# A change to a kernel

A Trainium2 kernel in raw Bass. Each change is traced through the code before it is run; then its result is given, and at the end why.

## The inputs

From the reference program:

~~~python
D_MODEL = 1024
BATCH = 1
SEQ = 256
DEPTH = 2
M_HEADS = 4
M_QK = 64
M_V = 128
M_WIDTH = M_HEADS * M_V
CONV_W = 4
A_HEADS = 8
A_HEAD_DIM = 64
A_WIDTH = A_HEADS * A_HEAD_DIM
Q_RANK = 256
KV_RANK = 128
IDX_HEADS = 8
IDX_DIM = 64
TOPK_MAX = 256
R_HEADS = 4
R_QK = 128
R_V = 128
R_WIDTH = R_HEADS * R_V
CHUNK = 128
Q_BLOCK = 128
N_BUCKETS = 32
MAX_DISTANCE = 128
ROPE_BASE = 10000.0
EPS = 1e-6
D_FF = -(((-8 * D_MODEL) // 3) // 256) * 256
IN_SPLITS = (M_HEADS * M_QK, M_HEADS * M_QK, M_WIDTH, M_HEADS, M_HEADS, M_WIDTH,
             Q_RANK, IDX_DIM, IDX_HEADS, KV_RANK,
             R_HEADS * R_QK, R_HEADS * R_QK, R_WIDTH, R_WIDTH,
             D_MODEL, D_MODEL, D_MODEL)
D_IN = sum(IN_SPLITS)
DEPTH_2 = 1
F32 = jnp.float32
PLE_DIM = 256
A_WIDTH_2 = A_HEADS * A_HEAD_DIM
MOBA_BLOCK = 256
MOBA_TOPK = 3
MOBA_QCHUNK = 16
SSD_D_INNER = D_MODEL
SSD_HEAD_DIM = 64
SSD_HEADS = SSD_D_INNER // SSD_HEAD_DIM
SSD_GROUPS = 2
SSD_D_STATE = 128
SSD_CONV = 4
def setup_inputs(seed=0):
    out = dict(first_inputs(seed))
    for name, value in second_inputs(seed + 1).items():
        if name != "x":
            out[name + "_2"] = value
    return out
def setup_inputs(seed=0):
    import zlib
    import numpy as np
    out = dict(_drawn_inputs(seed))
    spreads = {}
    factors = {'m_ibias': 64.0,
     'm_norm_g': 2.814,
     'a_kvnorm_g': 2.682,
     'd_skip_2': 9.285,
     'ssd_norm_g_2': 3.303,
     'b_rg_2': 14.205,
     'b_re_2': 19.499,
     'final_norm_g_2': 8.099,
     'conv_b_2': 2.892,
     'ffn_norm_g_2': 3.348}
    for name, (base, spread) in spreads.items():
        noise = np.random.default_rng([zlib.crc32(name.encode()), seed]).standard_normal(out[name].shape)
        drawn = base * np.exp(spread * noise) if base else spread * noise
        out[name] = jnp.asarray(drawn.astype(out[name].dtype))
    for name, factor in factors.items():
        out[name] = (out[name] * factor).astype(out[name].dtype)
    return out
~~~

## The kernel

This version passes the check below. Parts that the changes do not touch are left out, as marked.

~~~python
import math
from contextlib import ExitStack, contextmanager
import numpy as np
import concourse.bass as bass
from concourse import mybir
F32 = mybir.dt.float32
F32R = mybir.dt.float32r
ALU = mybir.AluOpType
ACT = mybir.ActivationFunctionType
AX = mybir.AxisListType
P = 128
SEQ = 256
TT = SEQ // P
D = 1024
# ... lines 15 to 18 left out
QC = 512
# ... lines 20 to 24 left out
TOPK = 64
# ... lines 26 to 37 left out
C_ID, C_MASK, C_QMASK, C_RET = 0, 128, 384, 512
# ... lines 39 to 41 left out
(S_N1, S_N2, S_NS, S_CW, S_CB, S_DTB, S_AL, S_DS, S_BR, S_SW, S_G1, S_END) = (
# ... lines 43 to 45 left out
        self.sem, self.reg, self.n = sem, 0, 0
# ... lines 47 to 51 left out
class Chain(Count):
    def __init__(self, sem, eng):
        super().__init__(sem)
        self.eng = eng
    def __call__(self, ins):
        ins.then_inc(self.sem, 1)
        self.eng.wait_ge(self.sem, self.up())
@contextmanager
def repeat(eng, name, trips, counts, per):
    with eng.Fori(0, trips) as i:
        saved = [(c, c.reg, c.n) for c in counts]
        for k, c in enumerate(counts):
# ... lines 64 to 69 left out
def program(nc, stream, const, small_in, x_in, onehot, relb, scratch, alibi, gains, p_in, out, per):
    ctx = ExitStack()
    with ctx:
        def sb(name, shape, dt=F32):
            return ctx.enter_context(nc.sbuf_tensor(name, shape, dt))
        def sem(name):
            return ctx.enter_context(nc.semaphore(name))
        raw = sb("raw", [P, RING, QK * QC])
        w_hi = sb("w_hi", [P, RING, QK * QC], F32R)
        w_lo = sb("w_lo", [P, RING, QK * QC], F32R)
        cst = sb("cst", [P, C_END])
        ident = cst[:, C_ID:C_ID + P]
# ... lines 82 to 86 left out
        small = sb("small", [P, L_END])
        x = sb("x", [P, TT, D])
        hT = sb("hT", [P, 2, KT, SEQ], F32R)
        xn = sb("xn", [P, TT, D])
        bias = sb("bias", [P, HEADS_A, WIN])
        mixT = sb("mixT", [P, 3, 2, 4, SEQ], F32R)
        heT = mixT[:, 0].rearrange("p a k t -> p (a k t)")[:, 0:2 * QK * SEQ].rearrange("p (a k t) -> p a k t", a=2, k=QK)
        logits = sb("logits", [P, HEADS_A, WIN])
        gates = sb("gates", [P, 2, TT, D])
# ... lines 96 to 101 stand in the diff
        rows2 = sb("rows2", [16, 2, SEQ])
        def ar(at, *shape):
            n = int(np.prod(shape))
            v = arena[:, at:at + n]
            if len(shape) == 2:
                return v.rearrange("p (a b) -> p a b", b=shape[1])
            if len(shape) == 3:
                return v.rearrange("p (a b c) -> p a b c", b=shape[1], c=shape[2])
            if len(shape) == 4:
                return v.rearrange("p (a b c d) -> p a b c d", b=shape[1], c=shape[2], d=shape[3])
            return v
# ... lines 113 to 117 left out
        gbuf, he = ar(0, TT, GLU), ar(TT * GLU, TT, GLU)
        K1 = 1024
        mqk_tok = ar(0, TT, 512)
        qkT = ar(0, 4, SEQ)
        conv_in = ar(K1, 4, SEQ + 3)
        m_out = ar(K1, TT, 4, 129)
        mv = ar(2 * K1 + 16, TT, 4, 129)
        sm = ar(3 * K1 + 64, TT, 512)
        A0 = 4 * K1 + 64
        rq = ar(A0, TT, 512)
        r_out = ar(A0, TT, 512)
        rk = ar(A0 + K1, TT, 512)
        rv = ar(A0 + 2 * K1, TT, 512)
        rg = ar(A0 + 3 * K1, TT, 512)
# ... lines 132 to 138 stand in the diff
        tmpy = mo
        qlatA = ar(0, 4, SEQ)
        qlatB = ar(A0 + K1, 4, SEQ)
        def qlat(h):
            return (qlatA if h < 4 else qlatB)[:, h % 4, :]
        bank = [ctx.enter_context(nc.psum_tensor(f"bank{i}", [P, 512], F32)) for i in range(8)]
        LIN, TR, AB = bank[0:2], bank[2:4], bank[4:8]
# ... lines 146 to 156 left out
        s_ad = sem("mix_read")
        s_var = sem("var_ready")
        s_std = sem("std_ready")
        s_rs = sem("rms_ready")
# ... lines 161 to 167 stand in the diff
        s_bf, s_bd = sem("bias_full"), sem("bias_read")
        s_exp = sem("exp_done")
        s_act = sem("act_out")
        s_x = sem("x_ready")
        s_g = sem("glu_gate")
        s_sm = sem("small_in")
        s_alibi = sem("alibi_in")
# ... lines 175 to 182 stand in the diff
        @block.sync
        def _(sp):
            sp.dma_start(x[:], x_in.rearrange("(t p) d -> p t d", p=P)).then_inc(s_cst, 16)
            sp.dma_start(cst[:], const).then_inc(s_cst, 16)
            sp.dma_start(relb_sb, relb).then_inc(s_cst, 16)
            sp.dma_start(onehot_sb, onehot).then_inc(s_cst, 16)
            sp.dma_start(small[:], small_in[0]).then_inc(s_sm, 16)
# ... lines 190 to 214 left out
        tok = [ar(0, TT, 512), ar(K1, TT, 512)]
        yb = ar(0, TT, D)
        conv2 = ar(2 * K1, 4, SEQ + 3)
        xbcT = [ar(3 * K1 + 16 + i * K1, 4, SEQ) for i in range(3)]
        xs = ar(6 * K1 + 16, TT, D)
        xdt = ar(8 * K1 + 16, TT, D)
        qkT2 = ar(10 * K1 + 16, 2, 4, SEQ)
        v2 = ar(12 * K1 + 16, TT, 512)
        cb = ar(13 * K1 + 16, 2, WIN)
# ... lines 224 to 229 left out
        tmpg2 = [ar(0, TT, 512), ar(K1, TT, 512)]
# ... lines 231 to 254 left out
        def _(pe):
            lo, tr, ab = Count(s_lo), Count(s_td), Count(s_ad)
            la, ld, nx, rot = Count(s_la), Count(s_ld), Count(s_nx), Count(s_rot)
            counts = [lo, tr, ab, la, ld, nx, rot]
# ... lines 259 to 264 left out
            def claim(b, reader):
# ... lines 266 to 268 left out
                c = la if reader == "act" else ld
                c.up()
                free[b] = (c, c.n)
            def product(lhs, nk, reader, between=None, feed=None, fed=False, each=None):
                if feed and not fed:
                    transposed(feed[0], KT // 2)
                for k0 in range(0, nk, QK):
# ... lines 276 to 281 left out
                    hi, lw = quarter()
# ... lines 283 to 313 left out
            def scores(b, at, k, q):
                pe.matmul(b[:, at:at + SEQ], k[:, 0:P], q, start=True, stop=True, skip_group_check=True)
                return pe.matmul(b[:, at + SEQ:at + WIN], k[:, P:SEQ], q[:, P:SEQ], start=True, stop=True,
                                 skip_group_check=True)
            def weighted(b, at, n, w, v):
                pe.matmul(b[:, at:at + n], w[:, 0:P], v(0), start=True, stop=True, skip_group_check=True)
                pe.matmul(b[:, at + n:at + 2 * n], w[:, P:SEQ], v(0), start=True, stop=False, skip_group_check=True)
                return pe.matmul(b[:, at + n:at + 2 * n], w[:, SEQ:WIN], v(1), start=False, stop=True,
                                 skip_group_check=True)
# ... lines 323 to 326 left out
            def layer(l):
# ... lines 328 to 330 left out
                def qk_by_feature():
                    pe.wait_ge(s_la, la.back(2))
                    transposed(lambda t, k: mqk_tok[:, t, k * P:(k + 1) * P], 4)
                product(hT, KT, "act", between=qk_by_feature)
                def small_by_feature():
                    pe.wait_ge(s_nx, nx.up())
# ... lines 337 to 339 left out
                for i in range(2):
                    hi, lw = quarter()
                    for f in range(4):
                        if f % 2 == 0:
                            claim(f // 2, "act")
                        for k in range(QK):
                            for n, (w, a) in enumerate(((hi, 0), (lw, 0), (hi, 1))):
                                mm = pe.matmul(LIN[f // 2][:, (f % 2) * SEQ:(f % 2 + 1) * SEQ], w[:, k, f * P:(f + 1) * P],
                                               cqT[:, a, k, :], start=(k == 0 and n == 0), stop=(k == QK - 1 and n == 2),
                                               skip_group_check=True)
# ... lines 350 to 352 left out
                def gate_rows():
                    pe.wait_ge(s_nx, nx.up())
# ... lines 355 to 361 left out
                for g in range(8):
# ... lines 363 to 365 left out
                    pe.matmul(b[:, P:WIN], qT[r, 1, g // 2, P:SEQ], kidxT[r, :], start=True, stop=True,
                              skip_group_check=True).then_inc(s_ab, 1)
                def gate_columns():
                    pe.wait_ge(s_nx, nx.up())
# ... lines 370 to 375 left out
                def rotated(src):
                    def turn():
                        pe.wait_ge(s_rot, rot.up())
# ... lines 379 to 399 left out
                pe.wait_ge(s_ad, ab.back(0))
                uk = small[:, L_UK:L_UK + 512].rearrange("p (a c) -> p a c", a=4)
                for j in range(4):
                    b = ab_bank()
                    r = slice(64 * (j % 2), 64 * (j % 2) + 64)
                    for i in range(2):
                        pair = 2 * (j // 2) + i
                        mm = pe.matmul(b[:, i * SEQ:(i + 1) * SEQ], uk[r, pair, :], qT[r, 0, pair, :], start=True, stop=True,
                                       skip_group_check=True)
                    mm.then_inc(s_ab, 1)
                def r_scores(h):
                    scores(ab_bank(), 0, rqT[:, 1, h, :], rqT[:, 0, h, :]).then_inc(s_ab, 1)
                    return ab.back(0)
# ... lines 413 to 420 left out
                pe.wait_ge(s_ad, ab.back(0))
                for h in range(HEADS_A):
                    b = ab_bank()
                    pe.matmul(b[:, 0:P], qlat(h)[:, 0:P], ckvT[:, 0:P], start=True, stop=True, skip_group_check=True)
                    pe.matmul(b[:, P:WIN], qlat(h)[:, P:SEQ], ckvT, start=True, stop=True,
                              skip_group_check=True).then_inc(s_ab, 1)
                def m_by_feature():
                    pe.wait_ge(s_nx, nx.up())
                    transposed(lambda t, k: m_out[:, t, k, 0:P], 4)
                def r_by_feature():
                    pe.wait_ge(s_nx, nx.up())
# ... lines 432 to 445 left out
                pe.wait_ge(s_ad, ab.back(0))
# ... lines 447 to 453 left out
                with repeat(pe, "ff_pe", FF_GROUPS - 1, counts, per):
# ... lines 455 to 459 left out
            def next_nx():
                pe.wait_ge(s_nx, nx.up())
# ... lines 462 to 464 left out
            def attention(latent):
                held = []
                def turned(h):
                    b = tr_bank()
                    for i in range(3):
                        mm = pe.transpose(b[:, i * P:(i + 1) * P], logits[:, h, i * P:(i + 1) * P], ident)
                    mm.then_inc(s_tr, 1)
                def value(h):
# ... lines 473 to 483 left out
                    pe.matmul(o, v[0], p[:, 0:SEQ], start=True, stop=False, skip_group_check=True)
                    mm = pe.matmul(o[:, P:SEQ], v[1], p[:, SEQ:WIN], start=False, stop=True, skip_group_check=True)
# ... lines 486 to 495 left out
                def out():
# ... lines 497 to 499 left out
                    uv = small[:, L_UV:L_UV + 512]
                    pe.wait_ge(s_ad, ab.back(0))
                    for j in range(2):
                        b = ab_bank()
                        for h in range(4 * j, 4 * j + 4):
                            mm = pe.matmul(b[64 * (h % 2):64 * (h % 2) + 64, (h // 2 % 2) * SEQ:(h // 2 % 2 + 1) * SEQ],
                                           uv[:, 64 * h:64 * h + 64], qlat(h), start=True, stop=True,
                                           skip_group_check=True)
                        mm.then_inc(s_ab, 1)
# ... lines 509 to 518 stand in the diff
                for k in range(QK):
                    for t in range(TT):
                        mm = pe.transpose(b[:, k * SEQ + t * P:k * SEQ + (t + 1) * P], he[:, t, k * P:(k + 1) * P], ident)
                mm.then_inc(s_tr, 1)
            def group():
                product(hT, KT, "dve")
            def down():
                pe.wait_ge(s_td, tr.back(0))
                for n in range(2):
                    hi, lw = quarter()
                    for t in range(TT):
                        for k in range(QK):
                            for a, w in ((0, hi), (1, hi), (0, lw)):
                                mm = pe.matmul(AB[2 * t + n][:, :], heT[:, a, k, t * P:(t + 1) * P], w[:, k, :],
                                               start=False, stop=True, skip_group_check=True)
                    mm.then_inc(s_used, 1)
            def small_product(c0, n):
                b = ab_bank()
                w = sw[:].rearrange("p a (k n) -> p a k n", k=KT)
                for t in range(TT):
                    for k in range(KT):
                        for i, (a, wa) in enumerate(((0, 0), (1, 0), (0, 1))):
                            mm = pe.matmul(b[:, t * n:(t + 1) * n], hT[:, a, k, t * P:(t + 1) * P], w[:, wa, k, c0:c0 + n],
                                           start=(k == 0 and i == 0), stop=(k == KT - 1 and i == 2), skip_group_check=True)
                mm.then_inc(s_ab, 1)
            def second():
                pe.wait_ge(s_x, xr.up())
                product(hT, KT, "act", feed=(x_cols, lambda: pe.wait_ge(s_x, xr.up())))
                pe.wait_ge(s_nx, nx.up())
                small_product(0, 16)
                def token_tiles(i):
                    def turn():
                        pe.wait_ge(s_la, la.back(2))
# ... lines 552 to 558 left out
                def decay_rows():
                    pe.wait_ge(s_nx, nx.up())
                    b = tr_bank()
                    for t in range(TT):
                        mm = pe.transpose(b[0:16, t * P:(t + 1) * P], da[:, t, :], ident)
                    mm.then_inc(s_tr, 1)
                def decay_columns():
                    pe.wait_ge(s_nx, nx.up())
                    b = tr_bank()
                    for t in range(TT):
                        mm = pe.matmul(b[:, t * 16:(t + 1) * 16], rows2[:, 1, t * P:(t + 1) * P], ident[0:16, 0:16], start=True,
                                       stop=True, skip_group_check=True)
# ... lines 571 to 574 left out
                for t in range(TT):
                    for i in range(2):
                        b = tr_bank()
                        for k in range(4):
                            mm = pe.transpose(b[:, k * P:(k + 1) * P], xbcT[i][:, k, t * P:(t + 1) * P], ident)
# ... lines 580 to 583 left out
                for h in range(HEADS_A):
# ... lines 585 to 587 left out
                    pe.matmul(b[:, 0:P], q[:, 0:P], k[:, 0:P], start=True, stop=True, skip_group_check=True)
                    pe.matmul(b[:, P:WIN], q[:, P:SEQ], k, start=True, stop=True, skip_group_check=True).then_inc(s_ab, 1)
                for g in range(4):
                    for h in range(4 * g, 4 * g + 4):
                        pe.matmul(ab_bank()[:, 0:SEQ], ident[0:16, h:h + 1].to_broadcast([16, P]), rows2[:, 1, :], start=True,
# ... lines 593 to 595 left out
                    if g == 0:
                        pe.wait_ge(s_nx, nx.up())
                    for h in range(4 * g, 4 * g + 4):
                        pe.wait_ge(s_pp, pp.up())
# ... lines 600 to 605 left out
                pe.wait_ge(s_ad, ab.back(0))
                product(mixT[:, 2], 4, "dve")
                product(mixT[:, 2], 4, "dve")
                pe.wait_ge(s_nx, nx.up())
# ... lines 610 to 626 left out
                with repeat(pe, "moe_pe", EXPERTS - 1, counts, per):
# ... lines 628 to 640 left out
            acts, pp, xr = Count(s_act), Count(s_pp), Count(s_x)
            counts += [acts, xr]
# ... lines 643 to 646 left out
            with repeat(pe, "layers_pe", LAYERS, counts, per) as l:
# ... lines 648 to 650 left out
            second()
        @block.scalar
        def _(act):
            hi = Count(s_hi)
# ... lines 655 to 663 stand in the diff
                s = hi.n % RING
                act.wait_ge(s_raw[s], raws[s].up(16))
                if hi.n >= RING:
                    act.wait_ge(s_used, used.up())
                hi.n += 1
                act.activation(w_hi[:, s, :], raw[:, s, :], ACT.Copy).then_inc(s_hi, 1)
            def unit(n, read=None, first=None, mid=None, feed=None, fed=False, early=None):
# ... lines 671 to 687 left out
                if read is None:
                    for _ in range(n - made):
                        high()
                    pos.up(n)
                    lin.up()
# ... lines 693 to 697 left out
                act.wait_ge(s_lin, lin.up())
                read(0).then_inc(s_la, 1)
                act.wait_ge(s_used, pos.up(n))
                read(1).then_inc(s_la, 1)
                high()
            def roots(n, at=0):
                act.wait_ge(s_var, var.up())
                act.activation(tiny[:, 16:16 + n], tiny[:, at:at + n], ACT.Sqrt).then_inc(s_std, 1)
            def split(dst, nk, gain=None, start=0):
                for k0 in range(start, start + nk, 2):
# ... lines 708 to 711 left out
                    else:
                        for k in range(2):
                            i = act.activation(dst[:, 0, k0 + k, :], b[:, k * SEQ:(k + 1) * SEQ], ACT.Copy,
                                               scale=small[:, gain + k0 + k:gain + k0 + k + 1])
                        i.then_inc(s_th, 1)
            def exp(dst, src, scale=1.0, func=ACT.Exp):
                act.wait_ge(s_arg, arg.up())
                act.activation(dst, src, func, scale=scale).then_inc(s_exp, 1)
            def x_root():
                roots(2)
                act.wait_ge(s_rs, rs.up())
# ... lines 723 to 726 left out
            def layer(l):
                act.wait_ge(s_sm, smc.up(32))
# ... lines 729 to 733 left out
                act.wait_ge(s_arg, arg.up())
# ... lines 735 to 751 left out
                ad.up(8)
# ... lines 753 to 755 left out
                def decays():
                    for h in range(4):
                        act.wait_ge(s_ad, ad.up(1))
                        act.activation(wexp[:, h % SLOTS], wexp[:, h % SLOTS], ACT.Exp).then_inc(s_exp, 1)
                gate(0, 0, first=decays)
                ad.up(8)
                gate(0, 1, mid=lambda: roots(8))
                ad.up(4 + 8)
                gate(1, 0, mid=lambda: roots(8))
                ad.up(8)
# ... lines 766 to 779 left out
            def attend_latent():
# ... lines 781 to 783 left out
                for j in range(2):
                    act.wait_ge(s_ab, ab.up())
                    dst = mixT[:, 2, 0, 2 * j:2 * j + 2, :].rearrange("p k t -> p (k t)")
                    act.activation(dst, AB[ad.n % 4][:, :], ACT.Copy).then_inc(s_th, 1)
                    ad.up()
            def glu(first=None, feed=None):
# ... lines 790 to 797 left out
                act.wait_ge(s_lin, lin.up())
                act.activation(gbuf[:, 0, :], LIN[0][:, 0:GLU], ACT.Silu, scale=inv(0)).then_inc(s_g, 1)
                act.wait_ge(s_used, pos.up(4))
# ... lines 801 to 805 left out
            def feed_forward(name, groups, l):
                glu(first=x_root, feed=L_N2)
                act.dma_start(small[:], small_in[l + 1]).then_inc(s_sm, 16)
                act.dma_start(gain1, gains[0]).then_inc(s_sm, 16)
                with repeat(act, name, groups - 1, counts, per):
# ... lines 811 to 814 left out
                    pos.up(2)
# ... lines 816 to 818 left out
                pos.up(2)
            def second():
                act.wait_ge(s_sm, smc.up(32))
                act.dma_start(bflat, alibi).then_inc(s_alibi, 16)
                act.activation(sw[:, 0, :], small[:, S_SW:S_G1], ACT.Copy).then_inc(s_sw, 1)
                act.wait_ge(s_arg, arg.up())
                def by_token(i):
                    return lambda t: copy(tok[i][:, t, :], t)
                def silu_conv(i):
                    act.wait_ge(s_arg, arg.up())
                    v = xbcT[i].rearrange("p a t -> p (a t)")
                    act.activation(v, v, ACT.Silu).then_inc(s_act, 1)
                def dt_logs():
                    exp(tn(464, 32), tn(432, 32), -1.0)
                    exp(tn(528, 32), tn(496, 32), 1.0, ACT.Ln)
                    act.activation(tiny[:, 720:736], small[:, S_AL:S_AL + 16], ACT.Exp).then_inc(s_exp, 1)
# ... lines 835 to 843 left out
                ad.up(1 + 2 + HEADS_A)
# ... lines 845 to 849 left out
                for g in range(4):
                    for h in range(4 * g, 4 * g + 4):
                        act.wait_ge(s_ad, ad.up())
                        act.activation(wexp[:, h % SLOTS], wexp[:, h % SLOTS], ACT.Exp).then_inc(s_ex2, 1)
                    ad.up()
# ... lines 855 to 857 left out
                for j in range(2):
                    act.wait_ge(s_pv, LAYERS * HEADS_A + SSD_HEADS + 4 * (j + 1))
                    dst = mixT[:, 2, 0, 2 * j:2 * j + 2, :].rearrange("p k t -> p (k t)")
                    act.activation(dst, AB[ad.n % 4][:, :], ACT.Copy).then_inc(s_th, 1)
                    ad.up()
# ... lines 863 to 873 left out
                ad.up()
# ... lines 875 to 877 left out
                with repeat(act, "moe_act", EXPERTS - 1, counts, per):
                    for _ in range(2):
# ... lines 880 to 883 left out
                        pos.up(2)
# ... lines 885 to 888 left out
                pos.up(2)
# ... lines 890 to 892 left out
                pos.up(2)
# ... lines 894 to 897 left out
            for _ in range(RING):
                high()
            with repeat(act, "layers_act", LAYERS, counts, per) as l:
                layer(l)
# ... lines 902 to 908 stand in the diff
                    pool.wait_ge(s_hi, r * RING + (i + 1))
                    nc.gpsimd.tensor_tensor(w_lo[:, i, :], raw[:, i, :], w_hi[:, i, :].bitcast(F32),
                                            ALU.subtract).then_inc(s_lo, 1)
        @block.vector
        def _(dve):
            lin, pos, tr, th, ab, ad, std, exps, la, ld, g, pv, xr = (
                Count(s_lin), Count(s_used), Count(s_tr), Count(s_th), Count(s_ab), Count(s_ad), Count(s_std),
                Count(s_exp), Count(s_la), Count(s_ld), Count(s_g), Count(s_pv), Count(s_x))
            smc, rs = Count(s_sm), Count(s_rs)
            own = Chain(s_ch_d, dve)
            smc.n = -16
            counts = [lin, pos, tr, th, ab, ad, std, exps, la, ld, g, pv, smc, rs, own]
            def unit(n, read=None):
                v = lin.up()
                if read is None:
                    pos.up(n)
# ... lines 925 to 927 left out
                dve.wait_ge(s_used, pos.up(n))
                read(1)
            def col(at, i=0):
                return small[:, at + i:at + i + 1]
# ... lines 932 to 951 left out
            def x_stats(gain):
# ... lines 953 to 956 left out
                dve.wait_ge(s_rs, rs.up())
            def split(dst, nk, gain=None, start=0):
                for k0 in range(start, start + nk, 2):
# ... lines 960 to 962 left out
                    for k in range(2):
                        hi = dst[:, 0, k0 + k, :].bitcast(F32)
                        bk = b[:, k * SEQ:(k + 1) * SEQ]
                        if gain is None:
                            i = dve.tensor_tensor(dst[:, 1, k0 + k, :], bk, hi, ALU.subtract)
                        else:
                            i = dve.scalar_tensor_tensor(dst[:, 1, k0 + k, :], bk, col(gain, k0 + k), hi, ALU.mult, ALU.subtract)
# ... lines 970 to 973 left out
            def ab_bank():
                ad.up()
                dve.wait_ge(s_ab, ab.up())
                return AB[(ad.n - 1) % 4]
# ... lines 978 to 991 left out
            def small_norms():
                dve.wait_ge(s_la, la.up(2))
# ... lines 994 to 1000 left out
                for t in range(TT):
                    i = dve.tensor_scalar(sm[:, t, 256:320], sm[:, t, 256:320], tc(52, t), None, ALU.subtract)
# ... lines 1003 to 1007 left out
                for t in range(TT):
                    dve.tensor_scalar(sm[:, t, 0:256], sm[:, t, 0:256], tc(32, t), None, ALU.mult)
                    dve.scalar_tensor_tensor(sm[:, t, 384:512], sm[:, t, 384:512], tc(34, t), small[:, L_KV:L_KV + P],
# ... lines 1011 to 1013 left out
                i.then_inc(s_nx, 1)
# ... lines 1015 to 1019 left out
            def gate_logs():
# ... lines 1021 to 1026 left out
                dve.tensor_tensor(gif[:, :, 4:8], fx, tn(144, TT, 4), ALU.subtract).then_inc(s_nx, 1)
# ... lines 1028 to 1038 left out
            def gate_rows():
# ... lines 1040 to 1047 left out
                dve.tensor_tensor(rows[:, 3, :], rows[:, 1, :], rows[:, 4, :], ALU.add).then_inc(s_nx, 1)
            def index_scores():
                for h in range(8):
# ... lines 1051 to 1054 left out
                    dve.wait_ge(s_ad, ad.back(0))
# ... lines 1056 to 1059 left out
            def take(n):
                for _ in range(n):
                    for i, c in ((0, slice(0, P)), (1, slice(P, WIN))):
                        if i == 0:
                            dve.memset(tc(1001), 0.0)
                        j = dve.max(lflat[:, 2 * WIN + 8 * i:2 * WIN + 8 * i + 8], work[:, c])
                    own(j)
                    for i, c in ((0, slice(0, P)), (1, slice(P, WIN))):
                        if i == 0:
                            dve.memset(tc(1002), 0.0)
                        j = dve.match_replace(work[:, c], lflat[:, 2 * WIN + 8 * i:2 * WIN + 8 * i + 8], work[:, c], TAKEN)
                    own(j)
            def rotate(*which):
                cos4 = cosv.unsqueeze(2).broadcast_to([P, TT, 4, 64])
                sin4 = sinv.unsqueeze(2).broadcast_to([P, TT, 4, 64])
                for src, at, copied in which:
                    dve.wait_ge(s_la, la.up(copied))
# ... lines 1077 to 1119 left out
            def head_norm(o, gate):
                sq = xflat[:, 0:1024].rearrange("p (t h d) -> p t h d", t=TT, h=4)
                mean, var, r = tn(56, TT, 4), tn(0, TT, 4), tn(32, TT, 4)
                own(dve.tensor_reduce(mean, o, AX.X, ALU.add))
                own(dve.tensor_scalar(mean, mean, 1.0 / P, None, ALU.mult))
                own(dve.tensor_tensor(o, o, spread(mean), ALU.subtract))
                own(dve.tensor_tensor(sq, o, o, ALU.mult))
                own(dve.tensor_reduce(var, sq, AX.X, ALU.add))
                own(dve.tensor_scalar(var, var, 1.0 / P, None, ALU.mult))
                rstd(8)
                own(dve.tensor_tensor(o, o, spread(r), ALU.mult))
                dve.tensor_tensor(o, o, heads(gate), ALU.mult).then_inc(s_nx, 1)
# ... lines 1132 to 1137 left out
            def less_maximum():
                for t, v, n in score_parts:
                    i = dve.tensor_tensor(v, v, row[:, t, :].unsqueeze(2).broadcast_to([P, HEADS_A, n]), ALU.subtract)
                i.then_inc(s_arg, 1)
            def over_sum():
# ... lines 1143 to 1145 left out
                i.then_inc(s_nx, 1)
# ... lines 1147 to 1152 left out
            def attend_latent():
                def latent(j):
                    dve.wait_ge(s_pv, pv.back(HEADS_A - 2 - 2 * j if j == 3 else 1))
                    ad.up()
                    dve.tensor_copy(two_heads(j), AB[(ad.n - 1) % 4][:, :]).then_inc(s_ad, 1)
# ... lines 1158 to 1166 left out
                for j in range(2):
                    dve.wait_ge(s_th, th.up())
                    ab.up()
                    ad.up()
                    dst = mixT[:, 2, 1, 2 * j:2 * j + 2, :].rearrange("p k t -> p (k t)")
                    hi = mixT[:, 2, 0, 2 * j:2 * j + 2, :].rearrange("p k t -> p (k t)").bitcast(F32)
                    dve.tensor_tensor(dst, AB[(ad.n - 1) % 4][:, :], hi, ALU.subtract).then_inc(s_ad, 1)
            def two_heads(j):
                return (qlatA if j < 2 else qlatB)[:, 2 * (j % 2):2 * (j % 2) + 2, :].rearrange("p a t -> p (a t)")
            def branch(g, n, first=False, last=False):
                def read(t):
# ... lines 1178 to 1185 left out
                    if last and t == 1:
                        i.then_inc(s_nx, 1)
                return read
            def residual(n):
                def read(t):
# ... lines 1191 to 1193 left out
                    if t == 1:
                        dve.memset(tc(1003), 0.0).then_inc(s_nx, 1)
                return read
            def glu(scale=None):
                lin.up()
                for t in range(TT):
                    dve.wait_ge(s_g, g.up())
                    if t == 1:
                        pos.up(4)
# ... lines 1203 to 1206 left out
            def hidden_low():
                dve.wait_ge(s_th, th.up())
                tr.up()
                b = TR[(tr.n - 1) % 2]
                dve.tensor_tensor(heT[:, 1].rearrange("p k t -> p (k t)"), b[:, :],
                                  heT[:, 0].rearrange("p k t -> p (k t)").bitcast(F32), ALU.subtract).then_inc(s_td, 1)
# ... lines 1213 to 1219 stand in the diff
                glu()
                with repeat(dve, name, groups - 1, counts, per):
                    hidden_low()
                    glu()
                    pos.up(2)
                hidden_low()
                dve.wait_ge(s_used, pos.up(2))
                x_back()
            def layer(l):
                dve.wait_ge(s_sm, smc.up(32))
                x_stats(L_N1)
                small_norms()
                dve.wait_ge(s_la, la.up(2))
# ... lines 1233 to 1245 left out
                index_scores()
                rotate((rk, 1024, 6))
                b = tr_bank()
                dve.tensor_copy(tiny[:, 184:192], b[:, 8:16]).then_inc(s_arg, 1)
# ... lines 1250 to 1256 stand in the diff
                        b = tr_bank()
                        dve.tensor_copy(dst[:, 2 * j:2 * j + 2, :].rearrange("p a t -> p (a t)"), b[:, :]).then_inc(s_td, 1)
                decay_args()
                dve.wait_ge(s_b, 64)
                dve.wait_ge(s_ad, ad.back(0))
                own(dve.tensor_tensor(logits[:], bias[:], keep.unsqueeze(1).broadcast_to([P, HEADS_A, WIN]), ALU.add))
                mlstm()
                dve.wait_ge(s_ad, ad.back(0))
# ... lines 1265 to 1269 left out
                dve.wait_ge(s_la, la.up(4))
# ... lines 1271 to 1276 left out
                dve.wait_ge(s_ad, ad.back(0))
                dve.wait_ge(s_la, la.up(2))
# ... lines 1279 to 1283 left out
                dve.wait_ge(s_ad, ad.back(0))
# ... lines 1285 to 1288 left out
                dve.wait_ge(s_la, la.up(8))
# ... lines 1290 to 1299 left out
                dve.wait_ge(s_la, la.up(4))
# ... lines 1301 to 1315 left out
            def route():
# ... lines 1317 to 1320 left out
                for t in range(TT):
                    i = dve.scalar_tensor_tensor(lg[:, t, :], b[:, 20 * t:20 * t + 20], tc(X_INV, t),
                                                 small[:, S_BR:S_BR + 20], ALU.mult, ALU.add)
                i.then_inc(s_ad, 1)
                dve.wait_ge(s_ad, ad.back(0))
# ... lines 1326 to 1329 left out
                dve.tensor_tensor(gp, lg[:, :, 0:4], m1.broadcast_to(four), ALU.subtract).then_inc(s_arg, 1)
# ... lines 1331 to 1343 left out
                dve.tensor_tensor(tn(952, TT, 4), m2.broadcast_to(four), m1.broadcast_to(four), ALU.subtract).then_inc(s_arg, 1)
# ... lines 1345 to 1356 left out
                own(dve.tensor_tensor(comb.rearrange("p t (g j) -> p t g j", g=4), og.unsqueeze(3).broadcast_to([P, TT, 4, 4]),
                                      cig.unsqueeze(2).broadcast_to([P, TT, 4, 4]), ALU.mult))
            def second():
                dve.wait_ge(s_sm, smc.up(32))
                g = small[:, S_N1:S_N1 + KT]
# ... lines 1362 to 1367 stand in the diff
                    i = dve.tensor_tensor(xn[:, t, :], x[:, t, :], gain1, ALU.mult)
                own(i)
                split(hT, QK, S_N1, KT // 2 + QK)
                rstd(2)
# ... lines 1372 to 1376 left out
                own(dve.tensor_tensor(tiny[:, 0:2], tiny[:, 0:2], first_inv, ALU.mult))
                own(dve.tensor_tensor(tiny[:, 0:2], tiny[:, 0:2], first_inv, ALU.mult))
                rstd(2)
                dve.tensor_tensor(tiny[:, X_INV:X_INV + 2], tiny[:, 32:34], first_inv, ALU.mult).then_inc(s_rs, 1)
# ... lines 1381 to 1388 stand in the diff
                for t in range(TT):
                    i = dve.scalar_tensor_tensor(f[:, t, :], b[:, 16 * t:16 * t + 16], tc(X_INV, t),
                                                 small[:, S_DTB:S_DTB + 16], ALU.mult, ALU.add)
                i.then_inc(s_ad, 1)
                dve.wait_ge(s_ad, ad.back(0))
# ... lines 1394 to 1398 left out
                dve.tensor_tensor(da, dt, tiny[:, 720:736].unsqueeze(1).broadcast_to([P, TT, 16]), ALU.mult).then_inc(s_nx, 1)
# ... lines 1400 to 1421 left out
                dve.tensor_tensor_scan(rows2[:, 1, :], ones[:], rows2[:, 0, :], 0.0, ALU.mult, ALU.add).then_inc(s_nx, 1)
# ... lines 1423 to 1437 left out
                dve.wait_ge(s_ad, ad.back(0))
                def by_head(v):
                    return v.rearrange("p t (h d) -> p t h d", h=SSD_HEADS)
                def gate_z(i):
                    dve.wait_ge(s_ad, ad.back(0))
# ... lines 1443 to 1449 left out
                dve.wait_ge(s_la, la.up(2 * 8))
                for g in range(4):
                    for h in range(4 * g, 4 * g + 4):
                        b = ab_bank()
                        if h >= SLOTS:
                            dve.wait_ge(s_pp, h - SLOTS + 1)
                        dve.scalar_tensor_tensor(wexp[:, h % SLOTS, 0:SEQ], b[:, 0:SEQ], cs[:, 0, h:h + 1], mask,
                                                 ALU.subtract, ALU.add)
                        dve.scalar_tensor_tensor(wexp[:, h % SLOTS, SEQ:WIN], b[:, P:SEQ], cs[:, 1, h:h + 1], mask[:, 0:P],
                                                 ALU.subtract, ALU.add).then_inc(s_ad, 1)
                    if g == 0:
                        skip = small[:, S_DS:S_DS + 16].unsqueeze(1).broadcast_to([P, TT, 16])
                        dve.tensor_tensor(by_head(yb), by_head(xs), over(skip), ALU.mult)
                        dve.tensor_tensor(by_head(xdt), by_head(xs), over(dt), ALU.mult).then_inc(s_nx, 1)
                    for h in range(4 * g, 4 * g + 4):
                        dve.wait_ge(s_ex2, h + 1)
                        dve.tensor_tensor(prob[:, h % SLOTS], wexp[:, h % SLOTS], cb[:, h // 8, :], ALU.mult).then_inc(s_pp, 1)
# ... lines 1467 to 1477 left out
                    ad.up()
                    yv = by_head(yb)[:, :, 4 * g:4 * g + 4, :]
                    src = AB[(ad.n - 1) % 4][:, :].rearrange("p (h t d) -> p t h d", h=4, t=TT)
# ... lines 1481 to 1485 left out
                for j in range(2):
                    dve.wait_ge(s_th, th.up())
                    ad.up()
                    dst = mixT[:, 2, 1, 2 * j:2 * j + 2, :].rearrange("p k t -> p (k t)")
                    hi = mixT[:, 2, 0, 2 * j:2 * j + 2, :].rearrange("p k t -> p (k t)").bitcast(F32)
                    dve.tensor_tensor(dst, AB[(ad.n - 1) % 4][:, :], hi, ALU.subtract).then_inc(s_ad, 1)
# ... lines 1492 to 1497 left out
                i.then_inc(s_nx, 1)
                dve.wait_ge(s_la, la.up(2 * 4))
# ... lines 1500 to 1514 left out
                with repeat(dve, "moe_dve", EXPERTS - 1, counts, per) as e:
                    for i in range(2):
                        hidden_low()
                        glu(lambda t: comb[:, t, bass.ds(e + i, 1)])
                        pos.up(2)
                hidden_low()
                glu(lambda t: comb[:, t, EXPERTS - 1:EXPERTS])
                pos.up(2)
                hidden_low()
                dve.wait_ge(s_used, pos.up(2))
                x_back()
                split(hT, KT)
                dve.wait_ge(s_la, la.up(4))
                for n in range(2):
                    for t in range(TT):
                        cols = slice(n * 512, (n + 1) * 512)
                        dve.wait_ge(s_la, la.up())
                        own(dve.tensor_tensor(ple[:, t, cols], ple[:, t, cols], tmpg2[n][:, t, :], ALU.mult))
                        own(dve.tensor_tensor(x[:, t, cols], x[:, t, cols], ple[:, t, cols], ALU.add))
                        own(squares(x[:, t, cols], xn[:, t, cols], D, 2 * n + t))
                own(dve.tensor_tensor(tiny[:, 0:2], tiny[:, 0:2], tiny[:, 2:4], ALU.add))
                dve.wait_ge(s_sm, smc.up(32))
                rstd(2)
# ... lines 1538 to 1544 stand in the diff
            for _ in range(2):
                dve.memset(tiny[:, 1000:1001], 0.0).then_inc(s_x, 1)
                dve.wait_ge(s_x, xr.up())
            with repeat(dve, "layers_dve", LAYERS, counts + [xr], per) as l:
                layer(l)
            second()
def split_rows(w):
    k, n = w.shape
    q = w.reshape(k // (QK * P), QK, P, n // QC, QC).transpose(3, 0, 2, 1, 4)
    return q.reshape(-1, P, QK * QC)
# ... lines 1555 to 1564 left out
def layer_stream(a, l):
# ... lines 1566 to 1568 left out
    small = np.concatenate([cq, kidx, widx, mi, mf, np.zeros((D, 48), np.float32), ckv], 1)
    p = {n: a[n][l] for n in ("p_m", "p_a", "p_r")}
    pr = split_rows(p["p_r"])
    parts = [split_rows(small), split_rows(np.concatenate([mq, mk], 1)), split_rows(mv), split_rows(rq),
# ... lines 1573 to 1585 left out
def second_params(a):
# ... lines 1587 to 1589 left out
    sw = np.concatenate([dtw, a["w_rg_2"][0], a["w_re_2"][0]], 1).reshape(KT, P, 36).transpose(1, 0, 2).reshape(P, 8 * 36)
    return np.concatenate([columns(a["mix_norm_g_2"][0]), columns(a["ffn_norm_g_2"][0]), columns(a["ssd_norm_g_2"][0]), cw,
                           columns(a["conv_b_2"][0]), rep(a["dt_bias_2"][0]), rep(a["a_log_2"][0]), rep(a["d_skip_2"][0]),
                           rep(a["b_rg_2"][0]), rep(a["b_re_2"][0]), sw, columns(a["final_norm_g"])], 1)
def alibi_bias():
    i = np.arange(P)
    out = np.zeros((P, HEADS_A, WIN), np.float32)
# ... lines 1597 to 1610 left out
def constants():
    f = np.float32
    i = np.arange(P)
    pos = np.arange(SEQ)
    mask = np.where(pos[None, :] >= i[:, None], 0, -BIG).astype(f)
    qmask = np.where(i[None, :] <= i[:, None], 0, -BIG).astype(f)
    lg = np.log1p(-np.exp2(-5.0 - np.arange(4)))
    diff = pos[None, :] - i[:, None]
    ret = [np.where(diff >= 0, np.exp(np.maximum(diff, 0) * g) * P ** -0.5, 0).astype(f) for g in lg]
    ang = pos.astype(f)[:, None] * (f(10000.0) ** (-np.linspace(0, 1, 64).astype(f)))[None, :]
# ... lines 1621 to 1623 left out
    onehot = np.zeros((BUCKETS, TT, WIN), f)
# ... lines 1625 to 1631 left out
def kernel(**a):
# ... lines 1633 to 1642 left out
    arrays = {
        "stream": np.concatenate(quarters),
        "const": const,
        "small_in": np.stack([layer_params(a, l) for l in range(LAYERS)]
                             + [np.concatenate([second, np.zeros((P, L_END - S_END), np.float32)], 1)]),
# ... lines 1648 to 1664 left out
~~~

## The check

Each version is built for the chip and then run in the instruction-level simulator with its race detector on. The run must end, and the outputs must be finite and agree with the reference within bounds. A version can fail by a data race, a semaphore race, a deadlock, NaN or inf, wrong values, a read of memory that it has not written, or a refusal by the build. The simulator fills memory that was never written with NaN and refuses most reads of bytes that still belong to an earlier tile. The race detector takes semaphore waits and drains, with what follows from them, as order. Queue order serves between TensorE's matmuls and transposes, except in the row-tile case below; on another engine it does not order a compute instruction's write after an earlier compute instruction's read, whatever the distance. It also counts as data races, when nothing orders them, two engines on one PSUM bank and 32-partition quadrant, reads included; two matmuls from different row tiles of one tiling mode into one bank and quadrant; and two Pool instructions in which different Q7 cores both read or both write the same 16 partitions, the cores being counted from each operand's start partition. A wait on an engine's compute instruction covers its earlier compute instructions. Most reads of SBUF or PSUM bytes last written under another tensor's name are refused, padding included.

## Change 1, to the kernel above

~~~diff
--- before.py
+++ after.py
@@ -96,6 +96,7 @@
         arena = sb("arena", [P, 14 * 1024 + 64])
         tiny = sb("tiny", [P, 1024])
         ones = sb("ones", [16, SEQ])
+        zeros = sb("zeros", [16, P], F32R)
         wexp = sb("wexp", [P, SLOTS, WIN])
         prob = sb("prob", [P, SLOTS, WIN])
         sw = sb("sw", [P, 2, 8 * 36], F32R)
@@ -132,7 +133,6 @@
         mo = ar(A0 + 4 * K1, TT, 512)
         qT = ar(A0 + 5 * K1, 2, 4, SEQ)
         rqT = ar(A0 + 7 * K1, 2, 4, SEQ)
-        rot = ar(A0 + 9 * K1, TT, 4, 64)
         kidxT = ar(A0 + 9 * K1 + 512, SEQ)
         ckvT = ar(A0 + 9 * K1 + 768, SEQ)
         conv_out = qkT
@@ -161,7 +161,7 @@
         s_nx = sem("normed")
         s_arg = sem("exp_arg")
         s_ex2 = sem("decay_exp")
-        s_pp = sem("pool_probs")
+        s_pp = sem("head_weights")
         s_sw = sem("small_weights_hi")
         s_rot = sem("rotated")
         s_pv = sem("values_summed")
@@ -175,8 +175,6 @@
         s_cst = sem("const_in")
         s_b = sem("bias_moved")
         s_ch_d = sem("dve_chain")
-        s_ch_a = sem("act_chain")
-        s_ch_p = sem("pool_chain")
         s_out = sem("out_written")
         s_z = sem("cleared")
         block = ctx.enter_context(nc.Block())
@@ -509,10 +507,9 @@
                 return step, out
             def seed():
                 pe.wait_ge(s_ad, ab.back(0))
-                for t in range(TT):
-                    for n in range(2):
-                        pe.matmul(AB[2 * t + n][:, :], ident, x[:, t, n * 512:(n + 1) * 512], start=True, stop=False,
-                                  skip_group_check=True)
+                for b in AB:
+                    pe.matmul(b[:, :], zeros[:], zeros[:, 0:1].to_broadcast([16, QC]), start=True, stop=False,
+                              skip_group_check=True)
             def hidden():
                 pe.wait_ge(s_ld, ld.back(0))
                 b = tr_bank()
@@ -655,9 +652,8 @@
             used, lin, tr, ab, raws = Count(s_used), Count(s_lin), Count(s_tr), Count(s_ab), [Count(s) for s in s_raw]
             var, arg, ad, rs, la, smc, pos = (Count(s_var), Count(s_arg), Count(s_ad), Count(s_rs), Count(s_la),
                                              Count(s_sm), Count(s_used))
-            own = Chain(s_ch_a, act)
             smc.n = -16
-            counts = [hi, used, lin, tr, ab, *raws, var, arg, ad, rs, la, smc, pos, own]
+            counts = [hi, used, lin, tr, ab, *raws, var, arg, ad, rs, la, smc, pos]
             def high():
                 if hi.n >= TOTAL_Q:
                     return
@@ -902,7 +898,9 @@
             second()
         @block.gpsimd
         def _(pool):
-            nc.gpsimd.memset(ones[:], 1.0)
+            nc.gpsimd.memset(ones[:], 1.0).then_inc(s_z, 1)
+            pool.wait_ge(s_z, 1)
+            nc.gpsimd.tensor_scalar(zeros[:], ones[:, 0:P], 0.0, None, ALU.mult)
             nc.gpsimd.memset(mv[:, :, :, P:P + 1], 1.0).then_inc(s_z, 1)
             with pool.Fori(0, TOTAL_Q // RING) as r:
                 for i in range(RING):
@@ -1213,7 +1211,8 @@
             def x_back():
                 for n in range(2):
                     for t in range(TT):
-                        i = dve.tensor_copy(x[:, t, n * 512:(n + 1) * 512], AB[2 * t + n][:, :])
+                        v = x[:, t, n * 512:(n + 1) * 512]
+                        i = dve.tensor_tensor(v, AB[2 * t + n][:, :], v, ALU.add)
                     i.then_inc(s_x, 1)
                 dve.wait_ge(s_x, xr.up(2))
             def feed_forward(name, groups):
@@ -1250,7 +1249,7 @@
                 dve.tensor_copy(tiny[:, 176:184], b[:, 0:8]).then_inc(s_td, 1)
                 dve.wait_ge(s_td, tr.back(0))
                 exps.up()
-                take(8)
+                take(TOPK // 8)
                 taken()
                 for dst in (rqT[:, 0], rqT[:, 1]):
                     for j in range(2):
@@ -1362,6 +1361,8 @@
                 dve.tensor_tensor(g, g, small[:, S_G1:S_G1 + KT], ALU.mult).then_inc(s_arg, 1)
                 dve.memset(conv2[:, :, 0:3], 0.0)
                 split(hT, KT // 2, S_N1)
+                dve.wait_ge(s_sw, 1)
+                dve.tensor_tensor(sw[:, 1, :], small[:, S_SW:S_G1], sw[:, 0, :].bitcast(F32), ALU.subtract).then_inc(s_nx, 1)
                 x_squares()
                 split(hT, QK, S_N1, KT // 2)
                 for t in range(TT):
@@ -1381,8 +1382,6 @@
                 dve.wait_ge(s_rs, rs.up())
                 for t in range(TT):
                     dve.tensor_scalar(x[:, t, :], xn[:, t, :], first_inv[:, t:t + 1], None, ALU.mult)
-                dve.wait_ge(s_sw, 1)
-                dve.tensor_tensor(sw[:, 1, :], small[:, S_SW:S_G1], sw[:, 0, :].bitcast(F32), ALU.subtract).then_inc(s_nx, 1)
                 unit(4)
                 b = ab_bank()
                 f = tn(400, TT, 16)
@@ -1538,7 +1537,7 @@
                 for t in range(TT):
                     dve.scalar_tensor_tensor(xn[:, t, :], x[:, t, :], tc(32, t), gain2, ALU.mult, ALU.mult).then_inc(s_x, 1)
             dve.wait_ge(s_cst, 64)
-            dve.wait_ge(s_z, 1)
+            dve.wait_ge(s_z, 2)
             for i in range(TT):
                 dve.wait_ge(s_bf, i + 1)
                 dve.tensor_copy(windows[:, i * WIN:(i + 1) * WIN], bank[i][0:HEADS_A, 0:WIN]).then_inc(s_bd, 1)
~~~

### Trace

1. The hunks in order.
 - A new SBUF tensor `zeros`, [16, 128] F32R, 512 bytes per partition.
 - The arena view `rot` goes; its neighbours keep their offsets.
 - `s_pp` gets another label; the semaphores `s_ch_a` and `s_ch_p` go.
 - `seed()` fills the four AB banks from `zeros` instead of `ident` times `x`.
 - ACT's `own` chain leaves its `counts`.
 - Pool fills `zeros` from `ones`; `s_z` now reaches 2.
 - `x_back` adds AB to `x` instead of copying AB over it.
 - `take(8)` becomes `take(TOPK // 8)`.
 - The low half of `sw`, with its `s_sw` wait and `s_nx` increment, moves earlier in DVE's `second()`.
 - DVE's opening wait becomes `s_z` 2.

2. Pool prologue. `memset(ones)` raises `s_z` to 1, `pool.wait_ge(s_z, 1)` follows, then `tensor_scalar(zeros[:], ones[:, 0:P], 0.0, None, ALU.mult)`, then the `mv` memset raises `s_z` to 2. The read of `ones` on the same engine is separated by a completion wait, which the Trainium skill's GPSIMD page asks for when cores could differ. Here every operand starts at partition 0 with 16 partitions, so core 0 does both. The values are 1.0 × 0.0 = 0, finite. The output is F32R in SBUF, as `w_lo` is on this engine. Can a wait on `s_z` be met by the wrong increment? The DVE wait was 1 and is now 2, so it still covers `mv`, and `zeros` with it. The second increment is issued only after the first has been waited for, so 2 means both.

3. Who orders PE's read of `zeros`? PE's products use `w_lo` behind `s_lo`. Pool posts `s_lo` from `w_lo` subtractions that come after the `zeros` write in its stream, and a wait on an instruction covers its engine's earlier ones. In addition the DVE memsets that raise the first `s_x` come after `s_z` 2. Either path precedes the first `seed()`, and `zeros` is never rewritten. No race and no unwritten byte here.

4. Operands of the seed matmul: stationary `zeros[:]` is K=16, M=128; moving `zeros[:, 0:1].to_broadcast([16, QC])` is 16 × 512 with step 0. Both are F32R, and the output is 512 fp32 = 2048 bytes, one bank. Is the repeated column legal? A step is just a count of elements along the partition; the printed code broadcasts a stationary operand the same way in `ident[0:16, h:h + 1].to_broadcast([16, P])`. For an F32R moving operand the skill gives no separate rule, so a small doubt remains.

5. Accumulation bits: `start=True` clears the bits of one bank across the quadrants written; M=128 covers all four. All 512 columns are written with 0 and their bits set. `down()` uses `start=False`, so its products add onto 0. On the first trip `AB[0]` to `AB[3]` each hold zero; middle trips add; the last leaves the feed-forward sum alone.

6. Could the K=16 matmul and the K=128 matmuls of `down()` count as different row tiles in one bank? They start at the same row and have different tiling sizes, so they are not two row tiles of one mode. Order also exists without the queue: `hidden()` transposes after the seed and increments `s_tr`; DVE's `hidden_low` answers with `s_td`; `down()` begins with `pe.wait_ge(s_td, tr.back(0))`. That wait covers PE instructions before the transposes. AB readers before the seed are held by `pe.wait_ge(s_ad, ab.back(0))`, retained.

7. `x_back`: `dve.tensor_tensor(v, AB[2 * t + n][:, :], v, ALU.add)` has one PSUM input and one SBUF input, so the single-PSUM-input rule holds, and it writes its own input elementwise. The four (n, t) pairs use banks 0, 2, 1, 3, and slices of 512 columns that do not overlap. The last PE write is covered by `dve.wait_ge(s_used, pos.up(2))` just before. The sum is x + FFN, the earlier value except for rounding order.

8. Does `x` still hold the residual then? Formerly `x` was dead between seed and `x_back`. Printed writers of `x` are the input DMA, `x_back`, the `first_inv` scaling, and the final PLE update, which follows `x_back`; `residual` is partly left out. In the printed expert loop only `hidden_low` and `glu` run, touching `heT`, arena and AB. Lines 1500 to 1514 are unprinted; no printed line puts scratch in `x`.

9. Was a DVE read of `x` ordered after its own earlier writes? `residual` signs off with `memset(tc(1003)...).then_inc(s_nx, 1)`, PE goes on from it, and the `s_used` wait returns the chain. PE's old reads of `x` in the seed vanish, removing a hazard; its `x_cols` transposes precede products whose results DVE has consumed.

10. Moved `sw` line. `wait_ge(s_sw, 1)` is met by ACT's copy near the start of its `second()`, behind only the `s_sm` wait and a DMA issue. DVE's preceding `split(hT, KT // 2, S_N1)` already needs ACT's later `s_th`, so no cycle forms. `small` is ready through `smc`. `sw[:, 1]` has no earlier reader.

11. Does the earlier `s_nx` shift a count? Between the new and old places the printed lines post `s_arg`, `s_rs` and chain values, no `s_nx`. It stays the first `s_nx` of `second()`, and PE's first `nx.up()` there guards `small_product(0, 16)`. That product needs `sw` and `hT`; `hT` is ordered by the main product. Its AB bank was last read in `x_back`, whose two `s_x` increments PE waits for: once directly and once through `feed`. The `x` scaling no longer lies before this increment, but PE does not read `x` there, and later `s_nx` increments cover it.

12. The removals. No printed line calls ACT's `own`, `s_ch_p` or the arena `rot`; PE's `rot` is its own `Count(s_rot)`. Lines that might name them are partly unprinted. `enumerate(counts)` loses the last ACT entry, so other indices stand. `TOPK // 8` = 64 // 8 = 8, same loop. The 512 bytes are small, and the SBUF total cannot be formed because RING and SLOTS are not printed.

13. Weighing. No printed line yields a race, a stuck wait or a wrong value. The riskiest new access is the read of `x` in `x_back`, closed by `dve.wait_ge(s_used, pos.up(2))` and by the absence of printed writers in between. Smaller doubts are the step-0 F32R operand and the SBUF margin. The forecast is that the version passes.

Verdict before the run: it passes the check (chance of passing: 86 in 100).

### Result

The version passed the check.

## Why change 1 passed

A near version failed with a data race:

~~~text
RaceCondition: Single-core race (core 0)
READ(ones) without proper synchronization with prior op WRITE(ones) which is Pool instruction #5, but this READ is only synchronized with Pool instructions through #4.
Prior Instruction I-5657 :  PL Memset out=[dt.float32@ones_set:[[256, 16], [1, 256]]] mode=Const constant=1065353216 
Current Instruction I-5658 :  PL TensorScalarPtr out=[dt.float32r@zeros_set:[[128, 16], [1, 128]]] in=[dt.float32@ones_set:[[256, 16], [1, 128]], 0] op0=AluOpType.mult reverse0=False op1=AluOpType.bypass reverse1=False apply_transpose=False is_tensor_scalar_addr=False is_scalar_tensor_tensor=False is_tensor_tensor_scan=False negate_second_output=False 
~~~

From that version to this one:

~~~diff
--- before.py
+++ after.py
@@ -176,5 +176,4 @@
         s_b = sem("bias_moved")
         s_ch_d = sem("dve_chain")
-        s_ch_a = sem("act_chain")
         s_out = sem("out_written")
         s_z = sem("cleared")
@@ -654,7 +653,6 @@
             var, arg, ad, rs, la, smc, pos = (Count(s_var), Count(s_arg), Count(s_ad), Count(s_rs), Count(s_la),
                                              Count(s_sm), Count(s_used))
-            own = Chain(s_ch_a, act)
             smc.n = -16
-            counts = [hi, used, lin, tr, ab, *raws, var, arg, ad, rs, la, smc, pos, own]
+            counts = [hi, used, lin, tr, ab, *raws, var, arg, ad, rs, la, smc, pos]
             def high():
                 if hi.n >= TOTAL_Q:
@@ -901,5 +899,6 @@
         @block.gpsimd
         def _(pool):
-            nc.gpsimd.memset(ones[:], 1.0)
+            nc.gpsimd.memset(ones[:], 1.0).then_inc(s_z, 1)
+            pool.wait_ge(s_z, 1)
             nc.gpsimd.tensor_scalar(zeros[:], ones[:, 0:P], 0.0, None, ALU.mult)
             nc.gpsimd.memset(mv[:, :, :, P:P + 1], 1.0).then_inc(s_z, 1)
@@ -1539,5 +1538,5 @@
                     dve.scalar_tensor_tensor(xn[:, t, :], x[:, t, :], tc(32, t), gain2, ALU.mult, ALU.mult).then_inc(s_x, 1)
             dve.wait_ge(s_cst, 64)
-            dve.wait_ge(s_z, 1)
+            dve.wait_ge(s_z, 2)
             for i in range(TT):
                 dve.wait_ge(s_bf, i + 1)
~~~

The risky place is the Pool prologue. The added `nc.gpsimd.tensor_scalar(zeros[:], ones[:, 0:P], 0.0, None, ALU.mult)` reads `ones`, which the instruction just before it on the same queue wrote.

The near version wrote `ones` with a plain `memset` and no wait. Its message names that pair: the Memset to `ones` (I-5657, Pool instruction #5) and the TensorScalarPtr reading it (I-5658), with the read ordered only through #4. By the check's rule, semaphore waits and drains, with what follows from them, give order; among compute instructions queue order serves only between TensorE's matmuls and transposes, except in the row-tile case.

In the passing version `.then_inc(s_z, 1)` on the memset and `pool.wait_ge(s_z, 1)` order the read. The `mv` memset then raises `s_z` to 2, so DVE's wait moves from 1 to 2. Left at 1, it could pass on the `ones` increment alone (not run).

The operands of the `ones` memset and of the `tensor_scalar` start at partition 0 and span 16 partitions, so one Q7 core does both. The Trainium skill's GPSIMD page warns about a different core's output, so harm on a chip from the near version's missing wait is unshown.

The other risk, `x_back` reading `x` and AB together, rests on `dve.wait_ge(s_used, pos.up(2))` and on no printed writer of `x` in between.

The trace in hindsight. The forecast was right. Step 2 decided it: it saw the completion wait between the two Pool instructions and the recount of `s_z` to 2.

Step 11 is false in "the printed lines post `s_arg`, `s_rs` and chain values": the nearby `s_arg` increment stands before `split(hT, KT // 2, S_N1)`, hence before the new place. Printed lines between the places post only `s_rs` and chain values. Its conclusion stands, though it leans on left-out helper lines, as do steps 8, 10 and 12. Step 8 is wrong to name AB among what `hidden_low` and `glu` touch: the printed `hidden_low` reads `TR[(tr.n - 1) % 2]`, and no printed line of either uses AB. Its point, that no printed line of the two writes `x`, is unaffected.

The result settles, for the checker, the step-0 F32R operand of step 4, the row-tile question of step 6 and the SBUF space of step 12.

To carry over. When a Pool instruction is added that reads what the preceding Pool instruction wrote, look for a semaphore wait between them, then recount every other wait on that semaphore.
